# A change to a kernel

A Trainium2 kernel in raw Bass. Each change is traced through the code before it is run; then its result is given, and at the end why.

## The inputs

From the reference program:

~~~python
D_MODEL = 1024
BATCH = 1
SEQ = 512
DEPTH = 2
CHUNK = 64
EPS = 1e-6
ROPE_THETA = 10000.0
MASK_VALUE = -1e30
A_HEADS = 8
A_KV_HEADS = 2
A_HEAD_DIM = 64
A_WIDTH = A_HEADS * A_HEAD_DIM
A_KV_WIDTH = A_KV_HEADS * A_HEAD_DIM
WINDOW = 128
WINDOW_CHUNKS = WINDOW // CHUNK
B_GROUPS = 8
B_GROUP_DIM = 64
B_WIDTH = B_GROUPS * B_GROUP_DIM
B_BLOCK = 128
C_HEADS = 4
C_KEY_DIM = 128
C_VAL_DIM = 128
C_WIDTH = C_HEADS * C_KEY_DIM
N_BRANCH = 3
BRANCH_WIDTH = 512
IN_SIZES = (A_WIDTH, A_KV_WIDTH, A_KV_WIDTH, A_WIDTH,
            B_WIDTH, B_WIDTH, B_WIDTH,
            C_WIDTH, C_WIDTH, C_WIDTH, C_WIDTH,
            N_BRANCH * D_MODEL)
IN_WIDTH = sum(IN_SIZES)
SPLIT_IDX = tuple(int(i) for i in np.cumsum(IN_SIZES)[:-1])
kernel_name = "hybrid_swa_gmlp_hgrn2_block"
_drawn_inputs = setup_inputs
def setup_inputs(seed: int = 0) -> dict:
    key = jax.random.key(seed)
    ks = jax.random.split(key, 16)
    f32 = jnp.float32
    x = jax.random.normal(ks[0], (BATCH, SEQ, D_MODEL), f32)
    offsets = jax.random.randint(ks[1], (BATCH, 1), 0, 1024, dtype=jnp.int32)
    positions = (offsets + jnp.arange(SEQ, dtype=jnp.int32)[None, :]).astype(jnp.int32)
    w_in = jax.random.normal(ks[2], (DEPTH, D_MODEL, IN_WIDTH), f32) * D_MODEL ** -0.5
    b_merge = jax.random.normal(ks[3], (DEPTH, N_BRANCH, D_MODEL), f32) * 0.1
    w_branch = jax.random.normal(ks[4], (DEPTH, N_BRANCH, BRANCH_WIDTH, D_MODEL), f32) * BRANCH_WIDTH ** -0.5
    w_out = jax.random.normal(ks[5], (DEPTH, D_MODEL, D_MODEL), f32) * (0.5 * D_MODEL ** -0.5)
    norm_g = 1.0 + 0.05 * jax.random.normal(ks[6], (DEPTH, D_MODEL), f32)
    final_g = 1.0 + 0.05 * jax.random.normal(ks[7], (D_MODEL,), f32)
    attn_sinks = 0.5 * jax.random.normal(ks[8], (DEPTH, A_HEADS), f32)
    sp_w = jax.random.normal(ks[9], (DEPTH, B_GROUPS, B_BLOCK, B_BLOCK), f32) * (0.5 * B_BLOCK ** -0.5)
    sp_b = 1.0 + 0.1 * jax.random.normal(ks[10], (DEPTH, B_GROUPS, B_BLOCK), f32)
    sp_ln_g = 1.0 + 0.05 * jax.random.normal(ks[11], (DEPTH, B_WIDTH), f32)
    sp_ln_b = 0.05 * jax.random.normal(ks[12], (DEPTH, B_WIDTH), f32)
    hgrn_lb = jax.random.normal(ks[13], (DEPTH, C_WIDTH), f32)
    hgrn_norm_g = 1.0 + 0.05 * jax.random.normal(ks[14], (DEPTH, C_WIDTH), f32)
    return {"x": x, "positions": positions, "w_in": w_in, "b_merge": b_merge,
            "w_branch": w_branch, "w_out": w_out, "norm_g": norm_g, "final_g": final_g,
            "attn_sinks": attn_sinks, "sp_w": sp_w, "sp_b": sp_b, "sp_ln_g": sp_ln_g,
            "sp_ln_b": sp_ln_b, "hgrn_lb": hgrn_lb, "hgrn_norm_g": hgrn_norm_g}
def setup_inputs(seed=0):
    import zlib
    import numpy as np
    out = dict(_drawn_inputs(seed))
    spreads = {}
    factors = {'b_merge': 5.188,
     'attn_sinks': 62.35,
     'sp_b': 3.819,
     'sp_ln_g': 21.896,
     'sp_ln_b': 22.33,
     'hgrn_norm_g': 5.009}
    for name, (base, spread) in spreads.items():
        noise = np.random.default_rng([zlib.crc32(name.encode()), seed]).standard_normal(out[name].shape)
        drawn = base * np.exp(spread * noise) if base else spread * noise
        out[name] = __import__('jax').numpy.asarray(drawn.astype(out[name].dtype))
    for name, factor in factors.items():
        out[name] = (out[name] * factor).astype(out[name].dtype)
    return out
~~~

## The kernel

This version passes the check below. Parts that the changes do not touch are left out, as marked.

~~~python
from contextlib import ExitStack
import numpy as np
import concourse.bass as bass
from concourse import mybir
DEPTH, T, D = 2, 512, 1024
P = 128
KT = D // P
TB = T // P
A_HEADS, HD = 8, 64
EPS = 1e-6
ROPE_THETA = 10000.0
MASK_VALUE = -1e30
# ... lines 13 to 16 left out
UNITS = ([("kv", 0), ("q", 0), ("q", 1)]
# ... lines 18 to 20 left out
         + [(k, i - (k == "mix")) for i in range(13) for k in ("merge", "mix") if 0 <= i - (k == "mix") < 12]
         + [("out", o) for o in range(4)])
NU = len(UNITS)
# ... lines 24 to 26 left out
FIRST = {UNITS[u]: n for n, (u, t) in enumerate(JOBS) if t == 0}
# ... lines 28 to 37 left out
BY_VECTOR = ("cf", "cq", "ag", "bu", "bg", "cg", "merge", "mix", "out")
# ... lines 39 to 56 left out
LAST_OUT = 2 * NU - 4
# ... lines 58 to 78 left out
def build(nc, x, positions, w_in, b_merge, w_branch, w_out, norm_g, final_g, attn_sinks, sp_w, sp_b,
# ... lines 80 to 87 left out
    with ctx:
# ... lines 89 to 100 left out
        WLO = at("w_lo", [P, RB, KT * UC], r_raw, f32r)
# ... lines 102 to 156 left out
        assert DEPTH == 2
# ... lines 158 to 183 left out
        OUTH = at("out_high", [P, TB, T], r_raw)
        FGB = at("final_g_rows", [P, D], r_cos)
        SQD = at("squares", [P, T], r_sg)
        ID = CST[:, 0:P]
        FREQ, SIGN2 = (CST[:, P + MASKS + c:P + MASKS + c + 1] for c in (0, 1))
        def mask(lev):
            return CST[:, P + 4 * lev:P + 4 * (lev + 1)].bitcast(mybir.dt.uint8)
        MASK4 = CST[:, P:P + 8].bitcast(mybir.dt.uint8)
        def vectors(layer):
            return (VL[:, layer, 8:32], *(VL[:, layer, c:c + 4] for c in (32, 36, 40, 44)))
        SQL, SQH, SQB, RO = (small[:, c:c + 4] for c in (96, 100, 104, 108))
        PJ = [ctx.enter_context(nc.psum_tensor(f"pj{b}", [P, T], f32)) for b in range(NJP)]
        M = [ctx.enter_context(nc.psum_tensor(f"mx{b}", [P, T], f32)) for b in range(5)]
        def sem(name):
            return ctx.enter_context(nc.semaphore(name))
        PER_LAYER = dict(
            side_in=16 * 5, pj_done=NJ, act_evac=sum(e == "a" for e, _ in EVAC_NO),
            vec_evac=sum(e == "v" for e, _ in EVAC_NO), norm_sum=1, rstd_ready=1, vT_done=1, va_ready=1, clamped=2,
            vb_ready=1, sg_ready=len(SG_JOBS), gm_ready=24, rope_done=5, k_swapped=1, scores_done=4, negmax_ready=4,
            exp_done=4, probs_ready=4, pT_done=4, pT_evac=4, pv_done=4, oa_evac=4, first_zero=1, sig_ready=2,
            logf_ready=2, c_keys=2, diff_done=2 * LEVELS + 4, decay_ready=2 * LEVELS + 4, ops_ready=2 * LEVELS + 2,
            lev_done=2 * LEVELS + 2, at_evac=2 * LEVELS + 2, khat_ready=2, khT_done=2, khT_evac=2, upd_done=2,
            state_ready=2, oc_done=2, oc_root=2, oc_scaled=2, ocT_done=2, oc_ready=2, wT_in=16, wT_ready=1,
            ln_stats=1, ln_rstd=1, ln_scaled=1, gv_ready=1, sv_done=4, gated=len(SG_JOBS), br_hi=len(GATE_JOBS),
            br_lo=len(GATE_JOBS), y_full=KT, y_hi=KT, y_lo=KT, pool_step=1)
        per_layer = {}
        def lsem(name):
            s = sem(name)
            per_layer[s.num] = PER_LAYER[name]
            return s
        def counted(layer):
            return lambda s, v: layer * per_layer[s.num] + v
        raw_in = [sem(f"raw_in{b}") for b in range(RB)]
        rawx_in = [sem(f"rawx_in{o}") for o in range(2)]
        w_hi, w_lo, w_lo_vec = sem("w_hi"), sem("w_lo"), sem("w_lo_vec")
        vec_step, act_step = sem("vec_step"), sem("act_step")
        side_in = lsem("side_in")
        pj_done = lsem("pj_done")
        act_evac, vec_evac = lsem("act_evac"), lsem("vec_evac")
        norm_sum, rstd_ready = lsem("norm_sum"), lsem("rstd_ready")
        vT_done, va_ready = lsem("vT_done"), lsem("va_ready")
        clamped, vb_ready, sg_ready, gm_ready = (
            lsem(n) for n in ("clamped", "vb_ready", "sg_ready", "gm_ready"))
        pool_step = lsem("pool_step")
        rope_done, k_swapped = lsem("rope_done"), lsem("k_swapped")
        scores_done, negmax_ready, exp_done = lsem("scores_done"), lsem("negmax_ready"), lsem("exp_done")
        probs_ready, pT_done, pT_evac, pv_done = lsem("probs_ready"), lsem("pT_done"), lsem("pT_evac"), lsem("pv_done")
        oa_evac, first_zero = lsem("oa_evac"), lsem("first_zero")
        sig_ready, logf_ready = lsem("sig_ready"), lsem("logf_ready")
        c_keys = lsem("c_keys")
        diff_done, decay_ready, ops_ready = lsem("diff_done"), lsem("decay_ready"), lsem("ops_ready")
        lev_done, at_evac = lsem("lev_done"), lsem("at_evac")
        khat_ready, khT_done, khT_evac = lsem("khat_ready"), lsem("khT_done"), lsem("khT_evac")
        upd_done, state_ready, oc_done = lsem("upd_done"), lsem("state_ready"), lsem("oc_done")
        oc_root, oc_scaled, ocT_done, oc_ready = (lsem(n) for n in ("oc_root", "oc_scaled", "ocT_done", "oc_ready"))
        wT_in, wT_ready = lsem("wT_in"), lsem("wT_ready")
        ln_stats, ln_rstd, ln_scaled, gv_ready = lsem("ln_stats"), lsem("ln_rstd"), lsem("ln_scaled"), lsem("gv_ready")
        sv_done = lsem("sv_done")
        gated, br_hi, br_lo = lsem("gated"), lsem("br_hi"), lsem("br_lo")
        y_full, y_hi, y_lo = lsem("y_full"), lsem("y_hi"), lsem("y_lo")
        sq_ready, ss_added = sem("sq_ready"), sem("ss_added")
        xg_hi, xg_lo = sem("xg_hi"), sem("xg_lo")
        ss_ready = sem("ss_ready")
# ... lines 247 to 252 stand in the diff
        p_half, p_turns = sem("p_half"), sem("p_turns")
        normT_done, p_norm, p_vec = sem("normT_done"), sem("p_norm"), sem("p_vec")
        p_bounds = sem("p_bounds")
        p_ms, p_root, p_rstd, p_diag = sem("p_ms"), sem("p_root"), sem("p_rstd"), sem("p_diag")
        vecT_done, p_diff, p_exp, p_trig, p_sin = sem("vecT_done"), sem("p_diff"), sem("p_exp"), sem("p_trig"), sem("p_sin")
        fg_in = sem("fg_in")
        o_done, o_sq, o_base, o_gain, o_rstd = (sem(n) for n in ("o_done", "o_sq", "o_base", "o_gain", "o_rstd"))
        xk_done, xk_evac, o_sum, o_root = sem("xk_done"), sem("xk_evac"), sem("o_sum"), sem("o_root")
        o_low, o_high, out_sent = sem("o_low"), sem("o_high"), sem("out_sent")
        magic = 1.5 * 2.0 ** 23
        two_pi = 2.0 * np.pi
        c1 = 6.28125
        c2 = float(np.float32(np.round((two_pi - c1) * 2.0 ** 21) / 2.0 ** 21))
        c3 = float(np.float32(two_pi - c1 - c2))
        def level_ops(p, lev):
            return HK[p] if lev == LEVELS - 1 else XL[lev % 2]
        def level_bank(lev):
            return (M[3][:, 0:T // 2], M[3][:, T // 2:T], M[4][:, 0:T // 2], M[4][:, T // 2:T], M[3][:, 0:T // 2])[lev]
        def out_bank(j):
            return (M[0:4] + PJ + M[4:])[j]
        def bank_of(n):
            return M[n] if n < 2 else PJ[n % NJP]
        def evacuated(eng, n, layer):
            which, value = EVAC_NO[n]
            s = act_evac if which == "a" else vec_evac
            eng.wait_ge(s, counted(layer)(s, value))
        def slot(v):
            return None if v in (LAST_OUT, LAST_OUT + 1) else (v - 2 * (v > LAST_OUT)) % RB
        def loads(v):
            return 16 * sum(slot(w) == slot(v) for w in range(v + 1))
        def jobs_to(v):
            return v // NU * NJ + JOBS_TO[v % NU]
        def hi_turn(v):
            layer, u = divmod(v, NU)
            return layer * (NU - len(ASIDE)) + u - sum(a < u for a in ASIDE)
        def hi_of(v):
            if v % NU in ASIDE:
                return WHX[ASIDE.index(v % NU)][:, :]
            return WHI[:, hi_turn(v) % WB, :]
        def hi_user(v):
            return max(w for w in range(v) if w % NU not in ASIDE and hi_turn(w) == hi_turn(v) - WB)
        def raw_of(v):
            return RAW[:, slot(v), :] if slot(v) is not None else RAWX[v - LAST_OUT][:, :]
        def unit_load(v):
            layer, u = divmod(v, NU)
            kind, i = UNITS[u]
            def w(col, n):
                return w_in[layer, :, col:col + n].rearrange("(k p) c -> p k c", p=P)
            buf = raw_of(v).rearrange("p (k c) -> p k c", c=UC)
            if kind == "mix":
                p, n = divmod(i, 3)
                rows = w_branch[layer, n, :, p * UC:(p + 1) * UC]
                return (buf[:, 0:4, :], rows.rearrange("(k p) c -> p k c", p=P))
            if kind == "out":
                return (buf, w_out[layer, :, i * UC:(i + 1) * UC].rearrange("(k p) c -> p k c", p=P))
            if kind == "kv":
                return (buf, w(AK, 2 * P))
            if kind == "merge":
                p, n = divmod(i, 3)
                return (buf, w(MG + n * D + p * UC, UC))
            if kind in ("ci", "bv"):
                c0 = CI if kind == "ci" else BV
                rows = w_in[layer, i * T:(i + 1) * T, c0:c0 + T]
# ... lines 316 to 318 left out
        def rows_of(v, half):
            kn = 4 if UNITS[v % NU][0] == "mix" else KT
# ... lines 321 to 324 left out
        def hi_part(v, half):
            k, c = rows_of(v, half)
            if v >= LAST_OUT:
                o = v - LAST_OUT
                return WOH[o // 2][:, k, o % 2 * UC:o % 2 * UC + UC]
            return hi_of(v).rearrange("p (k c) -> p k c", c=UC)[:, k, c]
        def lo_part(v, half):
            k, c = rows_of(v, half)
            if v >= LAST_OUT:
                o = v - LAST_OUT
                return WOL[o // 2][:, k, o % 2 * UC:o % 2 * UC + UC]
            return WLO[:, slot(v), :].rearrange("p (k c) -> p k c", c=UC)[:, k, c]
        def load_weights(eng, v):
            if slot(v) is None:
                eng.dma_start(*unit_load(v)).then_inc(rawx_in[v - LAST_OUT], 16)
            else:
                eng.dma_start(*unit_load(v)).then_inc(raw_in[slot(v)], 16)
        def weights_in(eng, v):
            if slot(v) is None:
                eng.wait_ge(rawx_in[v - LAST_OUT], 16)
# ... lines 345 to 353 left out
        def _(sp):
# ... lines 355 to 377 left out
            for v in range(RB, DEPTH * NU):
                if v == LAST_OUT:
                    sp.wait_ge(state_ready, counted(1)(state_ready, 2))
                elif v == LAST_OUT + 1:
                    sp.wait_ge(pj_done, NJ + JOBS_TO[UNITS.index(("mix", 9))])
# ... lines 383 to 393 left out
                if v == LAST_OUT - NU // 2:
# ... lines 395 to 404 left out
        def _(pe):
# ... lines 406 to 432 left out
            def program(layer):
                upto = counted(layer)
                def operands(n):
# ... lines 436 to 439 left out
                    if kind == "mix":
# ... lines 441 to 444 left out
                def claim(n, layer):
# ... lines 446 to 448 left out
                    elif t == 0:
                        pe.wait_ge(w_lo, layer * NU + u + 1)
                        pe.wait_ge(w_lo_vec, layer * NU + u + 1)
# ... lines 452 to 457 left out
                def project_both(n, layer):
                    claim(n, layer)
                    claim(n + 1, layer)
                    for k in range(KT):
                        if n == 0 and layer == 0:
# ... lines 463 to 467 left out
                            if k == KT // 4:
                                pe.wait_ge(w_lo, 1)
                            if k == KT // 2:
                                pe.wait_ge(w_lo_vec, 1)
# ... lines 472 to 482 left out
                def project(n, layer):
# ... lines 484 to 487 left out
                    if kind in ("ci", "bv"):
                        first = layer * NU + u - i
                        tok = slice((2 * i + t) * P, (2 * i + t + 1) * P)
                        for k in range(KT):
                            v = first + k // 4
                            if n == FIRST[(kind, 0)] and k == 4:
                                pe.wait_ge(w_lo, v + 1)
                                pe.wait_ge(w_lo_vec, v + 1)
# ... lines 496 to 500 left out
                    if kind == "mix" and i < 3 and t == 0:
# ... lines 502 to 614 left out
                            b = slice(tb * P, (tb + 1) * P)
                            last = pe.matmul(M[3 + hh][:, b], AT[:, hh, b], VC[:, tb, h * P:(h + 1) * P],
                                             start=True, stop=(tb == 0))
                            if tb > 0:
                                last = pe.matmul(M[3 + hh][:, b], QC[p][:, hh, b], ST[:, hh, tb - 1, :],
                                                 start=False, stop=True)
                    last.then_inc(oc_done, 1)
                def transpose_heads(p):
                    pe.wait_ge(oc_scaled, upto(oc_scaled, p + 1))
                    for hh in range(2):
                        for tb in range(TB):
                            b = slice(tb * P, (tb + 1) * P)
                            last = pe.transpose(M[3 + hh][:, b], AT[:, hh, b], ID)
                    last.then_inc(ocT_done, 1)
                def spatial(ct):
                    if ct == 0:
                        pe.wait_ge(wT_ready, upto(wT_ready, 1))
                        pe.wait_ge(gv_ready, upto(gv_ready, 1))
                        pe.wait_ge(oa_evac, upto(oa_evac, 4))
                    if ct == 3:
                        pe.wait_ge(gated, upto(gated, SG_JOBS.index(FIRST[("bu", 0)]) + 1))
                    bank = M[ct % 3]
                    for nb in range(TB):
                        for g in range(2):
                            c = (2 * ct + g) * HD
                            last = pe.matmul(bank[g * HD:(g + 1) * HD, nb * P:(nb + 1) * P], GV[:, nb, c:c + HD],
                                             WT[:, 2 * ct + g, :], start=True, stop=True)
                    last.then_inc(sv_done, 1)
                def x_to_tokens(j):
                    half, tb = divmod(j, TB)
                    if j == 0:
                        pe.wait_ge(gated, upto(gated, SG_JOBS.index(FIRST[("bu", 1)] + 1) + 1))
                    if j >= 2:
                        pe.wait_ge(xk_evac, j - 1)
                    for c in range(4):
                        last = pe.transpose(M[j % 2][:, c * P:(c + 1) * P],
                                            XT[:, 4 * half + c, tb * P:(tb + 1) * P], ID)
                    last.then_inc(xk_done, 1)
                hooks = {n: [] for n in range(NJ)}
                if layer == DEPTH - 1:
                    for j in range(2 * TB):
                        hooks[X_BACK + 3 * j].append((x_to_tokens, j))
                hooks[V_JOB + 2].append((transpose_values,))
                for j in range(4):
                    hooks[ATTN + 2 + 3 * j].append((transpose_probs, j))
                    hooks[ATTN + 3 + 3 * j].append((attend, j))
                for j in range(4):
                    hooks[ATTN + 3 * j].append((scores, j))
                for p, at_ in enumerate(STEPS):
                    hooks[at_["first"]].append((diagonal, p))
                    for lev in (0, 1):
                        hooks[at_["first"]].append((level, p, lev))
                    for lev in (2, 3):
                        hooks[at_["second"]].append((level, p, lev))
                    hooks[at_["last"]].append((level, p, LEVELS - 1))
                    for step, f in ((0, transpose_khat), (1, state_updates), (2, recurrent_out)):
                        hooks[at_["khat"] + step].append((f, p))
                    hooks[at_["heads"]].append((transpose_heads, p))
                for ct in range(4):
                    hooks[(25, 27, 27, 29)[ct]].append((spatial, ct))
                def out_tokens():
                    for j in range(2 * TB):
                        half, tb = divmod(j, TB)
                        rows = slice(tb * P, (tb + 1) * P)
# ... lines 679 to 685 stand in the diff
                            last = three(out_bank(j)[:, :], YH[:, k, rows], YL[:, k, rows], WOH[j // TB][:, k, :],
                                         WOL[j // TB][:, k, :], k == 0, k == KT - 1)
                            if k == KT - 1:
                                last.then_inc(o_done, 1)
                        if j == 0:
                            for k in range(KT):
                                pe.wait_ge(y_lo, upto(y_lo, k + 1))
                                add_y(0, k)
                                add_y(1, k)
                        elif j > 1:
                            for k in range(KT):
                                add_y(j, k)
                for n in range(NJ):
                    if n == FIRST[("out", 0)] and layer == DEPTH - 1:
                        out_tokens()
                        break
                    if n in (0, FIRST[("out", 0)]):
                        project_both(n, layer)
                    elif n not in (1, FIRST[("out", 0)] + 1):
                        project(n, layer)
                    if n == 1 and layer == 0:
                        pe.wait_ge(xT_evac, 5)
                    if n == 2 and layer == 0:
                        pe.wait_ge(xT_evac, KT)
                        pe.wait_ge(fill_done, 1)
                        pe.wait_ge(p_diag, 1)
                        for tb in range(TB):
                            last = pe.matmul(M[4][:, tb * P:(tb + 1) * P], ONE[:, :], DG[:, tb, :],
                                             start=True, stop=True)
                        last.then_inc(norm_sum, 1)
                    if n == 0 and layer > 0:
                        pe.wait_ge(ss_ready, layer)
                        pe.matmul(M[4][:, :], ONE[:, :], SS[:, :], start=True, stop=True)
                        for tb in range(TB):
                            last = pe.matmul(M[3][:, tb:tb + 1], SS[:, tb * P:(tb + 1) * P], ONE[:, 0:1],
                                             start=True, stop=True)
                        last.then_inc(norm_sum, 1)
                    for f, *a in hooks[n]:
                        f(*a)
            for layer in range(DEPTH):
                program(layer)
        @block.scalar
        def _(act):
            steps = [0]
            def chained(ins):
                steps[0] += 1
                ins.then_inc(act_step, 1)
                act.wait_ge(act_step, steps[0])
            act.dma_start(VN[:, :], norm_g.rearrange("l (k p) -> (l k) p", p=P)).then_inc(norm_in, 16)
            act.dma_start(VR[0:48, :], b_merge.rearrange("l n (k p) -> (l n k) p", p=P)).then_inc(vec_in, 16)
            act.dma_start(VR[48:56, :], hgrn_norm_g.rearrange("l (k p) -> (l k) p", p=P)).then_inc(vec_in, 16)
            act.dma_start(VR[56:64, :], hgrn_lb.rearrange("l (k p) -> (l k) p", p=P)).then_inc(vec_in, 16)
            def scaled_hi(k, layer):
                return act.activation(HH[:, k, :], XT[:, k, :], ACT.Copy, scale=VL[:, layer, k:k + 1])
            def split_half(v, half):
                act.activation(hi_part(v, half), raw_part(v, half), ACT.Copy).then_inc(w_hi, 1)
            def split_hi(v):
                weights_in(act, v)
                if v > LAST_OUT + 1:
                    act.wait_ge(pj_done, jobs_to(LAST_OUT - 1))
                elif v >= LAST_OUT:
                    act.wait_ge(pj_done, jobs_to(LAST_OUT - 3))
                elif v % NU == ASIDE[1]:
# ... lines 749 to 751 left out
                for half in range(2):
                    split_half(v, half)
# ... lines 754 to 777 left out
            split_half(0, 1)
# ... lines 779 to 792 left out
            def program(layer):
                upto = counted(layer)
                bm, hng, lb, oml, noml = vectors(layer)
                def evac(n):
# ... lines 797 to 800 left out
                    done = act_evac
# ... lines 802 to 804 left out
                    if kind in ("q", "k"):
# ... lines 806 to 812 left out
                        act.activation(QR[:, r % 3, :], src, ACT.Copy).then_inc(done, 1)
                    elif kind == "v":
                        act.activation(VF[:, :], src, ACT.Copy).then_inc(done, 1)
                    else:
# ... lines 817 to 820 left out
                        act.activation(dst[:, tb, :], src, fn, scale=RT[:, tb:tb + 1]).then_inc(done, 1)
# ... lines 822 to 916 left out
                def next_x(m):
# ... lines 918 to 921 left out
                    scaled_hi(m, DEPTH - 1).then_inc(xg_hi, 1)
# ... lines 923 to 964 left out
                if layer == DEPTH - 1:
# ... lines 966 to 998 left out
                for m in range(KT):
                    phase[FIRST[("mix", 3 * (m // 2) + 2)] + 1 + m % 2].append((y_high, m))
                    if layer < DEPTH - 1:
                        phase[FIRST[("out", 0)] + m + 1].append((next_x, m))
                for n in range(NJ + 4):
                    if layer == DEPTH - 1 and n >= FIRST[("out", 0)]:
# ... lines 1005 to 1007 left out
                        if j in (0, 2):
                            split_hi(LAST_OUT + 2 + j // 2)
# ... lines 1010 to 1012 left out
                    if n in PREP and 1 < layer * NU + PREP[n] < LAST_OUT:
                        split_hi(layer * NU + PREP[n])
                    if layer == DEPTH - 1 and n in (FIRST[("mix", 10)], FIRST[("mix", 11)]):
                        split_hi(LAST_OUT + (n > FIRST[("mix", 10)]))
                    for f, *a in phase[n]:
                        f(*a)
                    if n < NJ:
                        evac(n)
            for layer in range(DEPTH):
                program(layer)
        @block.gpsimd
        def _(pool):
            pool.memset(ONE[:, :], 1.0)
            pool.memset(EP, EPS)
            pool.memset(PIH, float(np.pi / 2)).then_inc(fill_done, 1)
            def sub(dst, full, hi):
                return pool.tensor_tensor(out=dst, in0=full, in1=hi.bitcast(f32), op=ALU.subtract)
            def split_lo(v):
                pool.wait_ge(w_hi, 2 * v + 1)
                sub(lo_part(v, 0), raw_part(v, 0), hi_part(v, 0)).then_inc(w_lo, 1)
            split_lo(1)
            pool.wait_ge(pos_in, 16)
            pool.tensor_copy(ANG[:, :], POSI[:, :]).then_inc(p_turns, 1)
            pool.wait_ge(p_turns, 1)
            pool.wait_ge(cst_in, 16)
            pool.tensor_scalar(ANG[:, :], ANG[:, :], FREQ, None, ALU.mult).then_inc(p_turns, 1)
            pool.wait_ge(p_turns, 2)
            pool.tensor_scalar(TRN[:, :], ANG[:, :], float(1.0 / two_pi), magic, ALU.mult, ALU.add).then_inc(p_turns, 1)
            pool.wait_ge(p_turns, 3)
            pool.tensor_scalar(TRN[:, :], TRN[:, :], -magic, None, ALU.add).then_inc(p_turns, 1)
            def program(layer):
                upto = counted(layer)
                def ln_affine():
                    pool.wait_ge(side_in, upto(side_in, 16 * 5))
                    pool.wait_ge(ln_scaled, upto(ln_scaled, 1))
                    pool.tensor_tensor(out=GV[:, :, :], in0=GV[:, :, :], op=ALU.mult,
                                       in1=LNG[:, :].unsqueeze(1).to_broadcast([P, TB, T])).then_inc(pool_step, 1)
                    pool.wait_ge(pool_step, upto(pool_step, 1))
                    pool.tensor_tensor(out=GV[:, :, :], in0=GV[:, :, :], op=ALU.add,
                                       in1=LNB[:, :].unsqueeze(1).to_broadcast([P, TB, T])).then_inc(gv_ready, 1)
                def branch_lo(n):
                    gi = GATE_JOBS.index(n)
                    pool.wait_ge(br_hi, upto(br_hi, gi + 1))
                    kind = KIND[n]
                    ct = n - FIRST[(kind, 0)]
                    if kind == "bg" and ct == 0:
                        pool.wait_ge(oc_done, upto(oc_done, 1))
                    if kind == "bg" and ct == 2:
                        pool.wait_ge(lev_done, upto(lev_done, 2 * (LEVELS + 1)))
                    if kind == "cg" and ct == 0:
                        pool.wait_ge(oc_done, upto(oc_done, 2))
                    sub(BRL[:, BRANCH[kind], ct, :], TT[:, gi % 2, :], BRH[:, BRANCH[kind], ct, :]).then_inc(br_lo, 1)
                def y_low(m):
                    pool.wait_ge(y_hi, upto(y_hi, m + 1))
                    sub(YL[:, m, :], TT[:, m % 2, :], YH[:, m, :]).then_inc(y_lo, 1)
                phase = {n: [] for n in range(NJ + 4)}
                phase[FIRST[("cq", 0)]].append((split_lo, layer * NU + ASIDE[0]))
                phase[23].append((ln_affine,))
                for n in GATE_JOBS:
                    late = KIND[n] == "cg" and n >= FIRST[("cg", 1)]
                    phase[STEPS[1]["heads"] + 1 if late else n + 2].append((branch_lo, n))
                for m in range(KT):
                    phase[FIRST[("mix", 3 * (m // 2) + 2)] + 1 + m % 2].append((y_low, m))
                for n in range(NJ + 4):
# ... lines 1077 to 1084 stand in the diff
                        split_lo(LAST_OUT + 2 + (n - NJ + 8) // 2)
            for layer in range(DEPTH):
                program(layer)
        @block.vector
        def _(dve):
            steps = [0]
            def chained(ins):
                steps[0] += 1
                ins.then_inc(vec_step, 1)
                dve.wait_ge(vec_step, steps[0])
            psteps = [0]
            def pchain(ins):
                psteps[0] += 1
                ins.then_inc(pro_step, 1)
                dve.wait_ge(pro_step, psteps[0])
            def angle_rest():
                dve.wait_ge(p_turns, 4)
                for c in (c1, c2, c3):
                    pchain(dve.scalar_tensor_tensor(out=ANG[:, :], in0=TRN[:, :], scalar=-c, in1=ANG[:, :],
                                                    op0=ALU.mult, op1=ALU.add))
                pchain(dve.tensor_scalar(ANG[:, :], ANG[:, :], 0.5, None, ALU.mult))
                dve.scalar_tensor_tensor(out=TRN[:, :], in0=ANG[:, :], scalar=-1.0, in1=ANG[:, :],
                                         op0=ALU.mult, op1=ALU.max).then_inc(p_half, 1)
            def first_low(k):
                dve.wait_ge(xg_hi, k + 1)
                dve.scalar_tensor_tensor(out=HL[:, k, :], in0=x_bank(k)[:, :], scalar=VL[:, 0, k:k + 1],
                                         in1=HH[:, k, :].bitcast(f32), op0=ALU.mult, op1=ALU.subtract)\
                   .then_inc(xg_lo, 1)
            def scaled_lo(k, layer, value):
# ... lines 1114 to 1123 stand in the diff
                dve.wait_ge(w_hi if q else quarter_hi, 1)
                k = slice(2 * q, 2 * q + 2)
                raw, hi, lo = (a.rearrange("p (k c) -> p k c", c=UC)[:, k, :]
                               for a in (raw_of(0), WHI[:, 0, :], WLO[:, 0, :]))
                dve.tensor_tensor(out=lo, in0=raw, in1=hi.bitcast(f32), op=ALU.subtract)\
                   .then_inc(w_lo if q else quarter_lo, 1)
            def x_stats(j):
                dve.wait_ge(x_in[j], 16)
                for tb in range(TB):
                    last = dve.bn_stats(XS[:, tb, j, :], XTOK[:, tb, 2 * j * P:2 * (j + 1) * P])
                return last
            dve.wait_ge(normT_done, 1)
            dve.tensor_copy(VL[:, :, 0:8], M[1][:, 0:16].rearrange("p (l c) -> p l c", l=2)).then_inc(p_norm, 1)
            dve.wait_ge(p_norm, 1)
            dve.wait_ge(cst_in, 16)
            dve.wait_ge(vecT_done, 1)
            for c, cn, r0 in ((8, 24, 0), (32, 4, 48)):
                dve.tensor_copy(VL[:, :, c:c + cn], PJ[2][:, r0:r0 + 2 * cn].rearrange("p (l c) -> p l c", l=2))
            dve.tensor_copy(LBT[:, 24:32], PJ[2][:, 56:64]).then_inc(p_vec, 1)
            first_low(0)
            quarter(0)
            first_low(1)
            x_stats(0)
            first_low(2)
            quarter(1)
            first_low(3)
            x_stats(1)
            split_half(0, 1)
            first_low(4)
            first_low(5)
            x_stats(2)
            first_low(6)
            first_low(7)
            split_lo(1)
            pchain(x_stats(3))
            for tb in range(TB):
                last = dve.bn_aggr(MV[:, tb, :], XS[:, tb, :, :])
            pchain(last)
            pchain(dve.tensor_tensor(out=MS, in0=MV[:, :, 0], in1=MV[:, :, 0], op=ALU.mult))
            dve.tensor_tensor(out=MS, in0=MS, in1=MV[:, :, 1], op=ALU.add).then_inc(p_ms, 1)
            dve.wait_ge(p_vec, 1)
            L0, L1, mx = LBT[:, 24:28], LBT[:, 28:32], LBT[:, 0:4]
            pchain(dve.tensor_tensor(out=mx, in0=L0, in1=L1, op=ALU.max))
            dve.tensor_tensor(out=LBT[:, 4:8], in0=L0, in1=mx, op=ALU.subtract)
            dve.tensor_tensor(out=LBT[:, 8:12], in0=L1, in1=mx, op=ALU.subtract).then_inc(p_diff, 1)
            def trig():
                dve.wait_ge(p_sin, 1)
                pchain(dve.tensor_tensor(out=SIN[:, :], in0=SH[:, :], in1=CH[:, :], op=ALU.mult))
                pchain(dve.tensor_scalar(SIN[:, :], SIN[:, :], SIGN2, None, ALU.mult))
                pchain(dve.tensor_tensor(out=COS[:, :], in0=SH[:, :], in1=SH[:, :], op=ALU.mult))
                dve.tensor_scalar(COS[:, :], COS[:, :], -2.0, 1.0, ALU.mult, ALU.add).then_inc(p_trig, 1)
                dve.wait_ge(p_trig, 1)
            def rstd_diagonal():
                dve.wait_ge(p_root, 1)
                dve.reciprocal(RT, MS).then_inc(p_rstd, 1)
                dve.wait_ge(p_rstd, 1)
                dve.tensor_tensor(out=DG[:, :, :], in0=ID.unsqueeze(1).to_broadcast([P, TB, P]),
                                  in1=RT.unsqueeze(2).to_broadcast([P, TB, P]), op=ALU.mult).then_inc(p_diag, 1)
            def bounds():
                dve.wait_ge(p_exp, 1)
                e0, e1, sm, p0, p1 = (LBT[:, c:c + 4] for c in (12, 16, 32, 36, 40))
                pchain(dve.tensor_tensor(out=sm, in0=e0, in1=e1, op=ALU.add))
                pchain(dve.reciprocal(sm, sm))
# ... lines 1187 to 1189 left out
                pchain(dve.tensor_tensor(out=VL[:, 0, 36:40], in0=p0, in1=p0, op=ALU.subtract))
                pchain(dve.tensor_tensor(out=VL[:, 1, 36:40], in0=p1, in1=p0, op=ALU.subtract))
# ... lines 1192 to 1195 left out
            def program(layer):
                upto = counted(layer)
                bm, hng, lb, oml, noml = vectors(layer)
                def evac(n):
# ... lines 1200 to 1215 left out
                    elif kind == "merge":
                        if i >= 2:
                            evacuated(dve, FIRST[("mix", i - 2)] + t, layer)
                        dve.tensor_tensor(out=GM[:, i % 2, t, :], in0=src, in1=RS[:, :], op=ALU.mult)\
                           .then_inc(vec_evac, 1)
                    elif kind == "mix":
# ... lines 1222 to 1304 left out
                def block4_diffs(p):
# ... lines 1306 to 1312 left out
                    dve.scalar_tensor_tensor(out=E[0][:, :].rearrange("p (b u) -> p b u", u=4), in0=b, scalar=2.0,
                                             in1=mid2.unsqueeze(2).to_broadcast([P, 2 * T // 4, 4]),
                                             op0=ALU.mult, op1=ALU.subtract).then_inc(diff_done, 1)
# ... lines 1316 to 1324 left out
                def diffs(p, lev):
# ... lines 1326 to 1330 left out
                    dve.tensor_tensor(out=e[:, :, 0, :], in0=mid, in1=b[:, :, 0, :], op=ALU.subtract)
                    dve.tensor_tensor(out=e[:, :, 1, :], in0=b[:, :, 1, :], in1=mid, op=ALU.subtract).then_inc(diff_done, 1)
# ... lines 1333 to 1388 left out
                def block_diffs(p):
                    b = BC[p][:, :, :].rearrange("p h (c t) -> p h c t", t=P)
                    dve.wait_ge(ops_ready, upto(ops_ready, (LEVELS + 1) * (p + 1) - 1))
                    for hh in range(2):
                        last = dve.tensor_tensor(out=E[1][:, hh * 3 * P:(hh + 1) * 3 * P].rearrange("p (c t) -> p c t", t=P),
                                                 in0=b[:, hh, 0:3, P - 1:P].to_broadcast([P, 3, P]),
                                                 in1=b[:, hh, 0:3, :], op=ALU.subtract)
# ... lines 1396 to 1446 left out
                def layer_norm_scale():
                    dve.wait_ge(ln_rstd, upto(ln_rstd, 1))
                    for tb in range(TB):
                        last = dve.tensor_scalar(GV[:, tb, :], GV[:, tb, :], MV[:, tb, 0:1], RL[:, tb:tb + 1],
                                                 ALU.subtract, ALU.mult)
# ... lines 1452 to 1478 left out
                def next_x(m):
# ... lines 1480 to 1487 left out
                    scaled_lo(m, DEPTH - 1, (layer + 1) * KT + m + 1).then_inc(xg_lo, 1)
# ... lines 1489 to 1534 left out
                        for lev in (2, 3):
                            phase[at_["first_ops"]].append((diffs, p, lev))
                    phase[at_["first_taken"]].append((take_block4, p))
                    for lev in (0, 1):
                        phase[at_["first_taken"]].append((take_level, p, lev))
                    for lev in (2, 3):
                        phase[at_["second_ops"]].append((operands, p, lev))
                    phase[at_["second_ops"]].append((diffs, p, 4))
                    for lev in (2, 3):
                        phase[at_["second_taken"]].append((take_level, p, lev))
                    phase[at_["second_taken"]].append((block_diffs, p))
                    phase[at_["last_taken"]].append((take_level, p, LEVELS - 1))
                    phase[at_["decayed"]].append((decayed, p))
                    phase[at_["khat"] + 2].append((states, p))
                    phase[at_["scaled"]].append((head_scaled, p))
                    phase[at_["heads"] + 1].append((heads_taken, p))
                phase[STEPS[0]["keys"]].append((split_lo, layer * NU + ASIDE[0]))
                for p in range(2):
                    recurrence(p)
                if layer == 0:
                    phase[ATTN + 1].append((bounds,))
                for j in range(4):
                    phase[ATTN + 1 + 3 * j].append((normalise, j))
                for p in range(2):
                    recurrence_rest(p)
                phase[STEPS[0]["first_taken"]].append((split_lo, layer * NU + UNITS.index(("cq", 1))))
                for j in range(4):
                    phase[ATTN + 4 + 3 * j].append((attn_out, j))
                phase[22].append((spatial_mask,))
                phase[22].append((layer_norm_stats,))
                phase[22].append((layer_norm_scale,))
                for n in SG_JOBS:
                    late = KIND[n] == "cg" and n >= FIRST[("cg", 1)]
                    phase[STEPS[1]["heads"] + 1 if late else n + 2].append((gate_product, n))
                for lev in (2, 3):
                    phase[STEPS[1]["first_ops"]].append((diffs, 1, lev))
                if layer < DEPTH - 1:
                    for m in range(KT):
                        phase[FIRST[("out", 0)] + m + 1].append((next_x, m))
                dve.memset(VB[64:128, 0, :], 0.0).then_inc(first_zero, 1)
                for n in range(NJ + 4):
                    if layer == DEPTH - 1 and n >= FIRST[("out", 0)]:
                        j = n - FIRST[("out", 0)]
                        for f, *a in phase[n]:
                            f(*a)
                        if j in (0, 2):
                            split_lo(LAST_OUT + 2 + j // 2)
                        if 1 <= j <= 2 * TB:
                            out_scaled(j - 1)
                        continue
                    v = layer * NU + (PREP[n] if n in PREP and UNITS[PREP[n] % NU] != ("cq", 1) else -NU)
                    early = n <= FIRST[("cf", 0)] or n < NJ and JOBS[n][0] >= UNITS.index(("merge", 0)) - 1
                    early = early and n != STEPS[1]["khat"] + 2
                    if 1 < v < LAST_OUT and early:
                        split_lo(v)
                    due = 1 < v < LAST_OUT and not early
                    for f, *a in phase[n]:
                        if due and (f in (normalise, bounds, gate_product)
                                    or f is diffs and n == STEPS[1]["block_ops"]
                                    or f is operands and n == STEPS[1]["second_ops"]):
                            split_lo(v)
                            due = False
                        f(*a)
# ... lines 1598 to 1604 stand in the diff
                program(layer)
_INS = ["x", "positions", "w_in", "b_merge", "w_branch", "w_out", "norm_g", "final_g", "attn_sinks", "sp_w",
        "sp_b", "sp_ln_g", "sp_ln_b", "hgrn_lb", "hgrn_norm_g"]
def kernel(**inputs):
    import numpy as _np
    import concourse.bacc as _bacc
    from concourse import mybir as _mybir
    from concourse.bass_utils import run_bass_kernel_spmd as _run
    nc = _bacc.Bacc("TRN2", target_bir_lowering=False, num_devices=1)
    arrays = {f"in_{n}": _np.ascontiguousarray(inputs[n]) for n in _INS}
    arrays["in_consts"] = constants()
    arrays["in_sp_w"] = _np.ascontiguousarray(_np.transpose(arrays["in_sp_w"], (0, 3, 1, 2)))
    args = {n[3:]: nc.dram_tensor(n, a.shape, _mybir.dt.from_np(a.dtype), kind="ExternalInput").ap()
            for n, a in arrays.items()}
    o = nc.dram_tensor("out_0", (1, T, D), _mybir.dt.float32, kind="ExternalOutput").ap()
    build(nc, out=o, **args)
    return _run(nc, [arrays], core_ids=[0]).results[0]["out_0"]
~~~

## The check

Each version is built for the chip and then run in the instruction-level simulator with its race detector on. The run must end, and the outputs must be finite and agree with the reference within bounds. A version can fail by a data race, a semaphore race, a deadlock, NaN or inf, wrong values, a read of memory that it has not written, or a refusal by the build. The simulator fills memory that was never written with NaN and refuses most reads of bytes that still belong to an earlier tile.

## Change 1, to the kernel above

~~~diff
--- before.py
+++ after.py
@@ -247,6 +247,7 @@
         x_in = [sem(f"x_in{j}") for j in range(KT // 2)]
         norm_in, vec_in, cst_in, pos_in = sem("norm_in"), sem("vec_in"), sem("cst_in"), sem("pos_in")
         first_in = [sem(f"first_in{q}") for q in range(2)]
+        first_out_lo = sem("first_out_lo")
         quarter_hi, quarter_lo = sem("quarter_hi"), sem("quarter_lo")
         fill_done, xT_done, xT_evac = sem("fill_done"), sem("xT_done"), sem("xT_evac")
         pro_step = sem("pro_step")
@@ -679,7 +680,7 @@
                         if j == 4:
                             evacuated(pe, FIRST[("mix", 11)] + 1, layer)
                         if j % TB == 0:
-                            pe.wait_ge(w_lo, LAST_OUT + 2 * half + 2)
+                            pe.wait_ge(*((w_lo, LAST_OUT + 2) if half else (first_out_lo, 2)))
                             pe.wait_ge(w_lo_vec, LAST_OUT + 2 * half + 2)
                         def add_y(j, k):
                             rows = slice(j % TB * P, (j % TB + 1) * P)
@@ -1077,8 +1078,6 @@
                     v = layer * NU + PREP.get(n, -NU)
                     if 1 < v < LAST_OUT:
                         split_lo(v)
-                    if layer == DEPTH - 1 and n in (FIRST[("mix", 10)], FIRST[("mix", 11)]):
-                        split_lo(LAST_OUT + (n > FIRST[("mix", 10)]))
                     for f, *a in phase[n]:
                         f(*a)
                     if layer == DEPTH - 1 and n in (NJ - 8, NJ - 6):
@@ -1114,10 +1113,10 @@
                 dve.wait_ge(xg_hi, value)
                 return dve.scalar_tensor_tensor(out=HL[:, k, :], in0=XT[:, k, :], scalar=VL[:, layer, k:k + 1],
                                                 in1=HH[:, k, :].bitcast(f32), op0=ALU.mult, op1=ALU.subtract)
-            def split_half(v, half):
+            def split_half(v, half, done=w_lo):
                 dve.wait_ge(w_hi, 2 * v + 1 + half)
                 dve.tensor_tensor(out=lo_part(v, half), in0=raw_part(v, half), in1=hi_part(v, half).bitcast(f32),
-                                  op=ALU.subtract).then_inc(w_lo_vec if half else w_lo, 1)
+                                  op=ALU.subtract).then_inc(w_lo_vec if half else done, 1)
             def split_lo(v):
                 split_half(v, 1)
             def quarter(q):
@@ -1598,7 +1597,8 @@
                     if due:
                         split_lo(v)
                     if layer == DEPTH - 1 and n in (FIRST[("mix", 10)] + 1, FIRST[("mix", 11)]):
-                        split_lo(LAST_OUT + (n > FIRST[("mix", 10)] + 1))
+                        split_half(LAST_OUT + (n > FIRST[("mix", 10)] + 1), 0, first_out_lo)
+                        split_half(LAST_OUT + (n > FIRST[("mix", 10)] + 1), 1)
                     if n < NJ:
                         evac(n)
             for layer in range(DEPTH):
~~~

### Trace

1. The hunks, in order.
   - A new semaphore `first_out_lo`.
   - PE in `out_tokens`: the wait at j = 0 becomes `first_out_lo` ≥ 2, and at j = 4 it becomes `w_lo` ≥ LAST_OUT+2. The `w_lo_vec` wait is unchanged.
   - GpSimd: the low splits of units LAST_OUT and LAST_OUT+1, half 0 (into WOL[0]), are removed.
   - Vector `split_half`: gains a parameter `done=w_lo`.
   - Vector loop: at mix 10 +1 and at mix 11, `split_lo` becomes half 0 (signalling `first_out_lo`) followed by half 1.

2. Write L = LAST_OUT = 2*NU-4. Does `w_lo` still reach each awaited value? Unit 0 adds one through `quarter(1)`, unit 1 through GpSimd `split_lo(1)`, and units 2..L-1 through GpSimd's `1 < v < LAST_OUT` and ASIDE calls, giving L. Previously L, L+1, L+2 and L+3 brought it to L+4, matching the old j = 4 wait of L+2*1+2. Now only L+2 and L+3 follow, at NJ-8 and NJ-6, giving L+2. The new wait at j = 4 asks for exactly L+2. The last ordinary claim, mix 11 (unit L-1), asks for L, which the removed increments did not supply.

3. Can PE pass j = 0 early? `first_out_lo` has two increments, one per unit, both from Vector and both in the last layer. The value 2 needs both. `w_lo_vec` ≥ L+2 covers half 1 of the same units. Both halves of WOL[0] are therefore complete before `add_y(0, 0)`.

4. Do the loop conditions select the right units? `n > FIRST[("mix", 10)] + 1` is false at mix 10 +1, giving L, and true at mix 11, giving L+1. Each runs once, under `layer == DEPTH - 1`. In `split_half(v, 0, first_out_lo)`, `w_lo_vec if half else done` picks `first_out_lo`; in the half 1 call it picks `w_lo_vec`. Earlier calls such as `split_half(0, 1)` keep the old result.

5. Could Vector hang on the new wait? Half 0 waits `w_hi` ≥ 2L+1, and half 1 already waited 2L+2 at the same spot. ScalarE's `split_hi` issues half 0 before half 1, so the new wait is weaker than the one behind it. No new cycle arises from it.

6. Are the operands ready and legal? `raw_part` is RAWX, loaded before ScalarE's `weights_in`; its half 0 read precedes the `w_hi` increment, so Vector sees landed bytes. `hi_part(...).bitcast(f32)` is ScalarE's result. Vector already performs this subtract on half 1 with the same dtypes, so the engine accepts the form. The output is SBUF, with no PSUM involved.

7. Does moving the WOL[0] half 0 write lose an order that GpSimd's queue gave? The `at` line of WOL is left out, so its aliases cannot be listed. ScalarE's `act.wait_ge(pj_done, jobs_to(LAST_OUT - 3))` precedes its `w_hi` increment, so Vector's write follows those PE jobs. GpSimd's earlier weight splits, `ln_affine` and `branch_lo` feed PE through `w_lo`, `gv_ready` and `br_lo`; those consumed by those jobs are finished. The half 1 write already relied on the same `w_hi` chain.

8. Which waits leave GpSimd with the removed block? `w_hi` ≥ 2L+1 and 2L+3. Its next work at the tail is `y_low(6)` at mix 11 +1, which waits `y_hi` ≥ 7 of the layer. ScalarE issues that `y_high` after `split_hi(L+1)` at mix 11. Then `split_lo(L+2)` waits `w_hi` ≥ 2L+5 itself. Its position is thus still behind ScalarE's splits.

9. Is a late reader of RAWX now exposed? Vector's splits precede `evac(mix 11)` in the loop, and the Trainium skill describes the Vector queue as strict FIFO, though that alone does not establish memory visibility. The explicit increments are attached to the subtracts, and PE waits on both before any output accumulation, so output work derived from `o_done` follows the reads. SP's full list of waits is left out; the ring slots for L+2 and L+3 exclude RAWX by `slot`.

10. Semaphore mixing: `first_out_lo` has one producer, and the tail of `w_lo` comes from GpSimd alone. One more semaphore is a small growth against the 256 on the core, of which some are reserved.

11. No printed line yields a failure. The riskiest access is Vector's new half 0 write into WOL[0]; ScalarE's `pj_done` wait followed by Vector's `w_hi` wait orders it, and `pe.wait_ge(first_out_lo, 2)` orders its readers. A hidden `w_lo` wait above L+2 or a hidden alias remains a small doubt. The forecast is a pass.

Verdict before the run: it passes the check (chance of passing: 87 in 100).

### Result

The version passed the check.

## Why change 1 passed

A near version failed with a semaphore race:

~~~text
SemaphoreRace: DVE (I-9322) increments semaphore 106:w_lo from 90 to 91 and is not ordered after PE (I-5894)'s wait for it >= 90, which can be met by Pool (I-7578) (incremented it to 90) and also by this update: on hardware the wait may pass after either.
~~~

From that version to this one:

~~~diff
--- before.py
+++ after.py
@@ -248,4 +248,5 @@
         norm_in, vec_in, cst_in, pos_in = sem("norm_in"), sem("vec_in"), sem("cst_in"), sem("pos_in")
         first_in = [sem(f"first_in{q}") for q in range(2)]
+        first_out_lo = sem("first_out_lo")
         quarter_hi, quarter_lo = sem("quarter_hi"), sem("quarter_lo")
         fill_done, xT_done, xT_evac = sem("fill_done"), sem("xT_done"), sem("xT_evac")
@@ -680,5 +681,5 @@
                             evacuated(pe, FIRST[("mix", 11)] + 1, layer)
                         if j % TB == 0:
-                            pe.wait_ge(w_lo, LAST_OUT + 2 * half + 2)
+                            pe.wait_ge(*((w_lo, LAST_OUT + 2) if half else (first_out_lo, 2)))
                             pe.wait_ge(w_lo_vec, LAST_OUT + 2 * half + 2)
                         def add_y(j, k):
@@ -1113,8 +1114,8 @@
                 return dve.scalar_tensor_tensor(out=HL[:, k, :], in0=XT[:, k, :], scalar=VL[:, layer, k:k + 1],
                                                 in1=HH[:, k, :].bitcast(f32), op0=ALU.mult, op1=ALU.subtract)
-            def split_half(v, half):
+            def split_half(v, half, done=w_lo):
                 dve.wait_ge(w_hi, 2 * v + 1 + half)
                 dve.tensor_tensor(out=lo_part(v, half), in0=raw_part(v, half), in1=hi_part(v, half).bitcast(f32),
-                                  op=ALU.subtract).then_inc(w_lo_vec if half else w_lo, 1)
+                                  op=ALU.subtract).then_inc(w_lo_vec if half else done, 1)
             def split_lo(v):
                 split_half(v, 1)
@@ -1597,5 +1598,5 @@
                         split_lo(v)
                     if layer == DEPTH - 1 and n in (FIRST[("mix", 10)] + 1, FIRST[("mix", 11)]):
-                        split_half(LAST_OUT + (n > FIRST[("mix", 10)] + 1), 0)
+                        split_half(LAST_OUT + (n > FIRST[("mix", 10)] + 1), 0, first_out_lo)
                         split_half(LAST_OUT + (n > FIRST[("mix", 10)] + 1), 1)
                     if n < NJ:
~~~

The easiest place to break is the count on `w_lo`. Moving half 0 of the first two output units to Vector puts a second engine's increments beside GpSimd's, while PE still waits on that count for ordinary units.

The near version did that. Its message says PE's wait for `w_lo` >= 90 can be met by Pool's increment to 90 and also by a DVE update, which is not ordered after the wait. Likely the wait is `pe.wait_ge(w_lo, layer * NU + u + 1)` for the last ordinary unit. In `split_half` Vector waits only on `w_hi`, so its increment could stand in for GpSimd's missing one, and PE could read an unfinished low part.

The rule: no increment from another engine that is ordered neither after the wait nor after the increments the wait counts may be able to satisfy the wait.

This version sends Vector's two half-0 increments to `first_out_lo` through `done`, and PE waits for both with `(first_out_lo, 2)`. Late in the run `w_lo` has GpSimd as sole producer. The j = 4 wait falls to `LAST_OUT + 2`: LAST_OUT earlier increments plus GpSimd's two for the last output units.

The trace in hindsight. The forecast was right. Steps 2, 3 and 10 decided it: the recount of `w_lo`, both `first_out_lo` increments being required, and one producer at the tail. Step 10 states the deciding fact in a single line and does not say that a Vector increment on `w_lo` could pass PE's ordinary wait, which is what the near version showed.

Step 2 rests on `PREP`, whose definition is left out, step 6 on the left-out `raw_part`, and step 7 on the left-out placement of `WOL`. The pass settles, for the simulator, the doubts about a hidden higher `w_lo` wait and a hidden alias; the chip is not run.

To carry over. When part of a split moves to another engine, check whether its increments still land on a semaphore that a consumer awaits for the first engine's work; if they move to their own semaphore, recount every later wait on the old one.
